# A change to a kernel

A Trainium2 kernel in raw Bass. Each change is traced through the code before it is run; then its result is given, and at the end why.

## The inputs

From the reference program:

~~~python
D_MODEL = 1024
BATCH = 1
SEQ = 512
DEPTH = 1
DEC_BATCH = 8
DEC_SEQ = 16
PAST_LEN = 512
CHUNK = 64
N_MEM = 256
EPS = 1e-6
GDN_HEADS = 4
GDN_DK = 128
GDN_DV = 128
GDN_CONV = 4
GDN_QK = GDN_HEADS * GDN_DK
GDN_V = GDN_HEADS * GDN_DV
GDN_CONV_DIM = 2 * GDN_QK + GDN_V
SC_DIM = 256
SC_GROUPS = 4
SC_CONV = 3
SB_HEADS = 4
SB_DH = 64
SB_W = SB_HEADS * SB_DH
SB_BLOCK = 128
D_MIX = GDN_V + SC_DIM + SB_W
IN_SIZES = (GDN_QK, GDN_QK, GDN_V, GDN_V, GDN_HEADS, GDN_HEADS,
            SC_DIM, SC_DIM, SC_DIM, SB_W, SB_W, SB_W)
D_IN = 2 * GDN_QK + 2 * GDN_V + 2 * GDN_HEADS + 3 * SC_DIM + 3 * SB_W
MEM_HEADS = 4
MEM_DH = 128
MEM_W = MEM_HEADS * MEM_DH
D_FF = 2816
FFN_CONV = 3
kernel_name = "hybrid_streaming_encoder_step"
F32 = jnp.float32
~~~

The reference program's inputs, by name, type and shape:

~~~text
x_prompt: float32 [1, 512, 1024]
x_sample: float32 [8, 16, 1024]
mem_prompt: float32 [1, 256, 1024]
state_gdn: float32 [1, 8, 4, 128, 128]
cache_gdn_conv: float32 [1, 8, 3, 1536]
cache_sc_conv: float32 [1, 8, 2, 256]
cache_sb_k: float32 [1, 8, 512, 4, 64]
cache_sb_v: float32 [1, 8, 512, 4, 64]
cache_mem_k: float32 [1, 8, 256, 4, 128]
cache_mem_v: float32 [1, 8, 256, 4, 128]
cache_ffn_conv: float32 [1, 8, 2, 2816]
norm_mix_g: float32 [1, 1024]
w_in: float32 [1, 1024, 3592]
gdn_conv_w: float32 [1, 4, 1536]
gdn_A_log: float32 [1, 4]
gdn_dt_bias: float32 [1, 4]
gdn_norm_g: float32 [1, 128]
sc_conv_w: float32 [1, 3, 256]
sc_norm_g: float32 [1, 256]
sb_norm_g: float32 [1, 256]
w_mix_out: float32 [1, 1024, 1024]
norm_mem_g: float32 [1, 1024]
mem_in_norm_g: float32 [1, 1024]
w_mq: float32 [1, 1024, 512]
w_mk: float32 [1, 1024, 512]
w_mv: float32 [1, 1024, 512]
mq_norm_g: float32 [1, 128]
mk_norm_g: float32 [1, 128]
w_mo: float32 [1, 512, 1024]
norm_ffn_g: float32 [1, 1024]
w_gate: float32 [1, 1024, 2816]
w_up: float32 [1, 1024, 2816]
ffn_conv_w: float32 [1, 3, 2816]
w_down: float32 [1, 2816, 1024]
~~~

## The kernel

This version passes the check below. Parts that the changes do not touch are left out, as marked.

~~~python
import concourse.bass as bass
from concourse import mybir
from contextlib import ExitStack
import math
F32 = mybir.dt.float32
F32R = mybir.dt.float32r
ALU = mybir.AluOpType
ACT = mybir.ActivationFunctionType
AX = mybir.AxisListType
P = 128
D_MODEL, SEQ, DEC_BATCH, DEC_SEQ, PAST_LEN = 1024, 512, 8, 16, 512
KD = D_MODEL // P
TOK = SEQ + DEC_BATCH * DEC_SEQ
PT = SEQ // P
NT = TOK // P
HALF = TOK // 2
N_MEM, EPS = 256, 1e-6
HEADS, DK = 4, 128
GDN_DIM = 3 * HEADS * DK
SC_DIM, SB_W, SB_DH = 256, 256, 64
# ... lines 21 to 27 left out
RMAX = 14.0
# ... lines 29 to 43 left out
EARLY = 1152
# ... lines 45 to 50 left out
CQ = R3 + 16 * TOK * 4
KT = CQ + 2 * TOK * 4
YB = KT + 2 * TOK * 4
TILE = 2048
# ... lines 55 to 61 left out
def hybrid_step(nc, A, O):
    ctx = ExitStack()
    with ctx:
        at_r5 = [R5]
        def at(name, shape, offset, dt=F32):
            return nc.alloc_sbuf_tensor_at(name, shape, dt, offset=offset)
# ... lines 68 to 76 left out
        def spread(ap, axis, shape):
            return ap.unsqueeze(axis).to_broadcast(shape)
# ... lines 79 to 82 left out
        scr = [at(f"scr{n}", [P, HEADS, P], R0 + 2048 * n) for n in range(10)]
# ... lines 84 to 89 left out
        SLOT = (EARLY, EARLY + 4096, EARLY + 8192, MEMV - 4096, RF, RF + 4096,
# ... lines 91 to 93 left out
        qbl = at("qbl", [P, 2, DEC_BATCH, 32], EARLY + 12288)
        ovs = [at(f"ovs{n}", [P, P], EARLY + 14336 + 512 * n) for n in range(2)]
        XT = [at(f"XT{n}", [P, HEADS, P], EARLY + TILE * n) for n in range(NT)]
        qkD = [at(f"qkD{n}", [P, HEADS, P], EARLY + TILE * (NT + n) if n < 2 else RF + TILE * (n - 2)) for n in range(NT)]
        LT = [at(f"LT{n}", [P, HEADS, P], R5 + TILE * n) for n in range(NT)]
        BT = TILE // 2
        XTb = [at(f"XTb{n}", [P, HEADS, BLOCK], R0 + TILE * (1, 1, 3, 3, 5)[n] + BT * (n % 2)) for n in range(NT)]
        Xb = [at(f"Xb{n}", [P, HEADS, BLOCK], MEMV - 4096 + BT * n if n < PT else R0 + TILE * 5 + BT) for n in range(NT)]
        lmb = [at(f"lmb{n}", [P, HEADS, BLOCK], MEMV + BT * n if n < PT else CQ + BT * (n - PT)) for n in range(LM_RING)]
        stS = at("stS", [P, DEC_BATCH, HEADS, P], R1 + 20480)
        stP = [at(f"stP{n}", [P, HEADS, P], R1 + 20480 + 16384 + 2048 * n) for n in range(2)]
        mkraw = [at(f"mkraw{n}", [P, 2, 512], R1 + 12288 + 4096 * n if n < 7 else EARLY) for n in range(DEC_BATCH)]
        kmT = [at(f"kmT{n}", [P, HEADS, N_MEM], EARLY + 4096 * n if n < 3 else R5 + 3328 + 4096 * (n - 3) if n < 5
                  else R1 + 4096 * (n - 5)) for n in range(DEC_BATCH)]
# ... lines 108 to 121 stand in the diff
        wraw = [at(f"wraw{n}", [P, BLK], R2 + BLK * 4 * n) for n in range(3)]
        wlo = [at(f"wlo{n}", [P, BLK], R2 + BLK * 4 * n, F32R) for n in range(3)]
        whi_gate = at("whi_gate", [P, BLK], EARLY + 4096, F32R)
        whi = [at(f"whi{n}", [P, BLK], R2 + BLK * 4 * (3 + n), F32R) for n in range(2)]
        qkvz = at("qkvz", [P, 16, TOK], R3)
        cq = at("cq", [P, 2, TOK], CQ)
# ... lines 128 to 131 left out
        sqx = [at(f"sqx{n}", [P, 2, TOK], EARLY + 5120 * n) for n in range(3)]
# ... lines 133 to 135 left out
        mrow = [at(f"mrow{n}", [P, D_MODEL], CQ + 4096 * n) for n in range(2)]
# ... lines 137 to 174 left out
        ident = keep("ident", [P, P])
        ones = keep("ones", [P, P])
        uptri = keep("uptri", [P, P])
        up16 = keep("up16", [P, P])
        same16 = keep("same16", [P, P])
# ... lines 180 to 211 left out
        beta = keep("beta", [P, NT, HEADS])
        gdec = keep("gdec", [P, NT, HEADS])
        gtmp = keep("gtmp", [P, 4, NT, HEADS])
        gcs = keep("gcs", [P, NT, 4, HEADS])
        lnr = keep("lnr", [P, NT, HEADS, 2])
        pick = keep("pick", [P, 64])
        ratio = keep("ratio", [P, NT, HEADS])
        gown = keep("gown", [P, HEADS, DEC_BATCH])
        kdec = keep("kdec", [P, NT, HEADS])
        bege = keep("bege", [P, NT, HEADS])
        etot = keep("etot", [P, NT, HEADS])
        etotS = keep("etotS", [P, HEADS, DEC_BATCH])
# ... lines 224 to 230 left out
        bank = [ctx.enter_context(nc.psum_tensor(f"bank{b}", [P, 512], F32)) for b in range(8)]
        bank_full = [sem(f"bank_full{b}") for b in range(8)]
        bank_free = [sem(f"bank_free{b}") for b in range(8)]
        w_loaded = [sem(f"w_loaded{n}") for n in range(3)]
        s = {n: sem(n) for n in (
# ... lines 236 to 242 stand in the diff
            "max_ready", "prob_ready", "om_hi", "qz_ready", "ffn_conv", "ffn_silu", "ahi_ready",
            "alo_ready", "out_sb", "out_mk", "out_mv", "out_rows", "out_frows", "out_pstate", "out_sstate",
            "quarters", "s_raw", "s_hi", "s_lo", *[f"t{n}_{k}" for n in ("raw", "hi", "lo") for k in ("gate", "up")],
            "rows_kept", "rows_back", "tap_ready", "out_y", "dve_chain", "act_chain", "pool_chain")}
        def flat(t):
            return t[:, :, :].rearrange("p a b -> p (a b)")
        def quad(b):
            return bank[b][:, :].rearrange("p (a b) -> p a b", a=4)
# ... lines 251 to 267 left out
        def tri(i):
            return uptri if i < PT else up16
# ... lines 270 to 280 left out
        def filled(eng, key):
            b, n = use[key]
            eng.wait_ge(bank_full[b], n)
            return b
        def evacuated(eng, key):
            b, n = use[key]
            eng.wait_ge(bank_free[b], n)
# ... lines 288 to 311 left out
        def cols(w, c0, n=256):
            blocks.append((w[:, c0:c0 + n].rearrange("(k p) c -> p k c", p=P), KD, n))
            return len(blocks) - 1
        def rows(w, k0, nk, c0):
            blocks.append((w[k0 * P:(k0 + nk) * P, c0:c0 + 512].rearrange("(k p) c -> p k c", p=P), nk, 512))
            return len(blocks) - 1
        B_CK = [rows(A["w_in"], k, 4, CKCOL) for k in (0, 4)]
        B_CQ = cols(A["w_in"], SCOL + 3 * SC_DIM)
        B_SC, B_SX = [cols(A["w_in"], SCOL + SC_DIM * n) for n in (1, 2)]
        B_QKV = [cols(A["w_in"], 256 * n) for n in range(6)]
        B_Z = [cols(A["w_in"], 256 * n) for n in (6, 7)]
        B_SB = cols(A["w_in"], SCOL)
        B_OUT = [[rows(A["w_mix_out"], k, 4, 512 * h) for k in (4, 0)] for h in range(2)]
        B_MK = [rows(A["w_mk"], k, 4, 0) for k in (0, 4)]
        B_MQ = [cols(A["w_mq"], 256 * n) for n in range(2)]
        B_MV = [rows(A["w_mv"], k, 4, 0) for k in (0, 4)]
        B_MO = [[rows(A["w_mo"], 0, 4, 512 * h)] for h in range(2)]
        B_GU = [(cols(A["w_gate"], 256 * n), cols(A["w_up"], 256 * n)) for n in range(FT // 2)]
        B_DN = [[rows(A["w_down"], k, min(4, FT - k), 512 * h) for k in range(0, FT, 4)] for h in range(2)]
# ... lines 331 to 336 stand in the diff
                return whi_gate[:, :].rearrange("p (k c) -> p k c", k=nk)
            return t[i % len(t)][:, 0:nk * n].rearrange("p (k c) -> p k c", k=nk)
        NI = 20
# ... lines 340 to 342 left out
        GN = (4, 5, 6, 7, 0, 1, 2, 3)
        UNITS = [(name, i, c, h) for name, i in [("sC", B_SC), ("sx", B_SX)] + [(("qkv", n), b) for n, b in enumerate(B_QKV)]
                 for c in range(2) for h in range(2)]
        EVENTS = NI + 3
# ... lines 347 to 359 left out
        def _(pe):
            T = nc.tensor
            def take(key, long=False, at=None):
                at = "long" if long else at or ring[0]
                b = rings[at][ring_at[at] % len(rings[at])]
                ring_at[at] += 1
                turns[b] += 1
                use[key] = (b, turns[b])
                if turns[b] > 1:
                    pe.wait_ge(bank_free[b], turns[b] - 1)
                return b
            def done(ins, key):
                ins.then_inc(bank_full[use[key][0]], 1)
            def step(ins, key):
# ... lines 374 to 425 left out
            def fill():
                unit(*next(fills), at="few")
# ... lines 428 to 656 left out
            for u, (name, i, c, h) in enumerate(UNITS):
# ... lines 658 to 675 left out
                    turn_values(back)
                if valued is not None:
                    values(valued)
# ... lines 679 to 694 stand in the diff
                    b = take((name, i))
                    for h in range(HEADS):
# ... lines 697 to 720 stand in the diff
                if n < len(LM_ORDER):
                    l, i = LM_ORDER[n]
                    pe.wait_ge(s["lm_ready"], n + 1)
# ... lines 724 to 1106 left out
        def _(sp):
            D = sp.dma_start
            def load_w(i):
                if i >= 3:
                    passed(sp, i - 3)
                D(wv(wraw, i), blocks[i][0]).then_inc(w_loaded[i % 3], 16)
            D(gains[:, :, :], A["gains"]).then_inc(s["gains_loaded"], 16)
            D(wv(wraw, 0)[:, 0:2, :], blocks[0][0][:, 0:2, :]).then_inc(s["w_first"], 16)
            for p in range(X_PARTS):
                if p == 1:
                    D(wv(wraw, 0)[:, 2:4, :], blocks[0][0][:, 2:4, :]).then_inc(w_loaded[0], 16)
                D(xT[:, 2 * p:2 * p + 2, :], A["xT"][:, 2 * p:2 * p + 2, :]).then_inc(s[f"x_loaded{p}"], 16)
            load_w(1)
            D(lanes[:, :], A["lanes"]).then_inc(s["small_loaded"], 16)
            load_w(2)
            D(mrow[0][:, :], A["mem_prompt"][0:P, :]).then_inc(s["mrow_loaded"], 16)
            D(mrow[1][:, :], A["mem_prompt"][P:2 * P, :]).then_inc(s["mrow_loaded"], 16)
            def load_mem_k(bt):
                D(kmT[bt][:, :, :], A["cache_mem_k"][bt]).then_inc(s[f"k_cache_loaded{bt}"], 16)
            def load_k(bt):
                D(kTs[bt][:, :, :], A["cache_sb_k"][bt]).then_inc(s[f"k_cache_loaded{bt}"], 16)
            def load_v(bt):
                D(vraw[bt][:, :, :], A["cache_sb_v"][bt].rearrange("(j p) c -> p j c", p=P)).then_inc(s[f"v_cache_loaded{bt}"], 16)
            for i in range(3, B_OUT[0][0]):
# ... lines 1131 to 1141 left out
                if i == B_QKV[3]:
                    for x in range(2):
                        filled(sp, ("z", N_S + x, 1))
                        for bt in (4 + 2 * x, 5 + 2 * x):
                            load_k(bt)
                if i == B_QKV[4]:
                    for x in range(2):
                        filled(sp, ("ov", N_S + x))
                        for bt in (4 + 2 * x, 5 + 2 * x):
                            load_v(bt)
                if i == B_QKV[1]:
                    for t in range(NT):
                        evacuated(sp, ("ck", 0, t))
                    for col, name in ((0, "sb_k"), (256, "sb_v")):
                        D(O["p_" + name].rearrange("(t p) c -> p t c", p=P), ckv[:, 0:PT, col:col + 256])\
                            .then_inc(s["out_sb"], 16)
                        D(O["s_" + name], ckv[:, PT, col:col + 256]).then_inc(s["out_sb"], 16)
# ... lines 1159 to 1166 stand in the diff
            load_w(B_OUT[1][0])
            filled(sp, ("o", PT - 1))
            evacuated(sp, ("dS", PT - 1))
            D(xres[:, 0:PT, :], A["x_prompt"].rearrange("(t p) c -> p t c", p=P)).then_inc(s["xres_loaded"], 16)
            D(xres[:, PT, :], A["x_sample"]).then_inc(s["xres_loaded"], 16)
            D(O["p_gdn_state"].rearrange("h k v -> k h v"), stP[(PT - 1) % 2][:, :, :]).then_inc(s["out_pstate"], 16)
            for h in range(HEADS):
                for g in range(2):
                    evacuated(sp, ("dSs", h, g))
            for bt in range(DEC_BATCH):
                D(O["s_gdn_state"][bt].rearrange("h k v -> k h v"), stS[:, bt, :, :]).then_inc(s["out_sstate"], 16)
            D(memT[:, :, :], A["memT"]).then_inc(s["memT_loaded"], 16)
            load_mem_k(2)
            load_w(B_OUT[1][1])
            sp.wait_ge(s["ylo_ready"], 8)
            D(gmem[:, :], A["norm_mem_g"].partition_broadcast(P)).then_inc(s["gm_loaded"], 16)
            D(flanes[:, :], A["flanes"]).then_inc(s["f_loaded"], 16)
            for bt in (3, 4):
                load_mem_k(bt)
            for i in range(B_MK[0], B_MO[0][0] + 1):
                load_w(i)
                if i == B_MQ[1]:
                    D(gffn[:, :], A["norm_ffn_g"].partition_broadcast(P)).then_inc(s["gm_loaded"], 16)
                    for t in range(2):
                        evacuated(sp, ("mk", 0, t))
                    D(O["p_mem_k"].rearrange("(t p) c -> p t c", p=P), mkout[:, :, :]).then_inc(s["out_mk"], 16)
# ... lines 1193 to 1208 left out
            D(O["p_mem_v"].rearrange("(t p) c -> p t c", p=P), memv[:, :, :]).then_inc(s["out_mv"], 16)
# ... lines 1210 to 1212 left out
            for i in range(B_GU[0][1], B_DN[0][0] + 2):
                if i == B_GU[1][1]:
# ... lines 1215 to 1217 left out
                    D(kept, xres[:, :, :]).then_inc(s["rows_kept"], 16)
                load_w(i)
            sp.wait_ge(s["ffn_conv"], FT)
            D(O["ffn_conv"], fcst[:, :, :]).then_inc(s["out_frows"], 16)
            for i in range(B_DN[0][0] + 2, NB):
                load_w(i)
                if i == B_DN[0][0] + 2:
                    passed(sp, ("dn", 0, LEAD - 1))
                    sp.wait_ge(s["rows_kept"], 16)
                    D(xres[:, :, :], kept).then_inc(s["rows_back"], 16)
            for half in range(2):
                for t in range(NT):
# ... lines 1230 to 1232 left out
                    D(dst, xres[:, t, c]).then_inc(s["out_y"], 16)
            for name, n in (("out_sb", 4), ("out_mk", 1), ("out_mv", 1), ("out_rows", 2), ("out_frows", 1),
                            ("out_pstate", 1), ("out_sstate", DEC_BATCH), ("out_y", 2 * NT)):
                sp.wait_ge(s[name], 16 * n)
        @block.gpsimd
        def _(pool):
            G = nc.gpsimd
            chain = [0]
            def link(ins):
                chain[0] += 1
                ins.then_inc(s["pool_chain"], 1)
                pool.wait_ge(s["pool_chain"], chain[0])
# ... lines 1245 to 1247 left out
            G.memset(ones[:, :], 1.0).then_inc(s["ones_ready"], 1)
# ... lines 1249 to 1259 left out
            G.tensor_tensor(add4[:, :], add4[:, :], ident[:, 96:104], ALU.add).then_inc(s["add4_ready"], 1)
# ... lines 1261 to 1302 left out
            for l in range(LEVELS):
                up = lmask[:, l + 1, :] if l < LEVELS - 1 else uptri[:, :]
                link(G.tensor_tensor(lmask[:, l, :], up, lmask[:, l, :], ALU.subtract))
            link(G.tensor_copy(lmask[lower, 0:LEVELS - 1, upper], lmask[lower, 0:LEVELS - 1, lower]))
            link(G.tensor_copy(bident[upper, :], ident[upper, upper]))
            link(G.tensor_copy(bident[lower, :], ident[lower, lower]))
            link(G.tensor_tensor(newi[:, 0:P], same16[:, :], up16[:, :], ALU.subtract))
            for q in range(1, 8):
                link(G.tensor_tensor(newi[:, 0:16], newi[:, 0:16], newi[:, 16 * q:16 * q + 16], ALU.add))
            link(G.tensor_copy(newm[0:64, 96:112], newi[0:64, 0:16]))
            link(G.tensor_copy(newm[64:P, 112:128], newi[64:P, 0:16]))
            G.tensor_scalar(newi[:, :], newm[:, :], -1.0, 1.0, ALU.mult, ALU.add).then_inc(s["consts"], 1)
            past = [n for n in range(NI) if not is_sample(n)]
            for n in past:
                evacuated(pool, ("z", n, 0))
                for t, v in ((att_a, 0.0), (att_m, 1.0)):
                    own = t[n % DEEP][:, 512:640]
                    ins = sel(out=own, in_=own, compare_op=ALU.is_ge, fill=v, base=-1, pattern=[[-1, P]], channel_multiplier=1)
                ins.then_inc(s["past_ready"], 1)
            def decays(i):
# ... lines 1323 to 1359 stand in the diff
                level_mask(n)
                if n == 15:
                    for j in range(NT):
# ... lines 1363 to 1367 left out
            for i in B_OUT[0]:
                cut_lo(i)
            evacuated(pool, ("vn", PT))
            for h in range(HEADS):
                if h >= 2:
                    filled(pool, ("dSs", h - 2, 1))
                G.tensor_tensor(vmask[h % 2][:, :, :], spread(smp_vn[:, h, :], 1, [P, DEC_BATCH, P]),
                                spread(own8[:, :], 2, [P, DEC_BATCH, P]), ALU.mult).then_inc(s["vm_ready"], 1)
# ... lines 1376 to 1391 left out
            def weight_sums(kind, j):
# ... lines 1393 to 1397 left out
                G.tensor_tensor(corner(w, 0, 1), corner(w, 1, 1), corner(w, 0, 1), ALU.subtract).then_inc(s["traw_" + kind], 1)
                pool.wait_ge(s["traw_" + kind], 2 * seventh(kind, j) - 1)
                link(G.tensor_tensor(t[:, 1], corner(w, 1, 1), t[:, 0], ALU.subtract))
                G.tensor_tensor(t[:, 2], corner(w, 1, 0), t[:, 1], ALU.subtract).then_inc(s["traw_" + kind], 1)
# ... lines 1402 to 1406 left out
        def _(act_e):
# ... lines 1408 to 1410 left out
            def link(ins):
                chain[0] += 1
                ins.then_inc(s["act_chain"], 1)
                e.wait_ge(s["act_chain"], chain[0])
# ... lines 1415 to 1427 left out
            def rstd(col, n=1, width=D_MODEL, sem="rstd_ready"):
                link(V(stat[:, 1, col:col + n], stat[:, 0, col:col + n], ACT.Ln, bias=epsc[:, :], scale=1.0 / width))
                V(stat[:, 2, col:col + n], stat[:, 1, col:col + n], ACT.Exp, scale=-0.5).then_inc(s[sem], 1)
# ... lines 1431 to 1438 left out
            def token_hi(p):
                e.wait_ge(s[f"x_loaded{p}"], 16)
                for k in (2 * p, 2 * p + 1):
                    V(xhi[:, k, :], xT[:, k, :], ACT.Copy, scale=gains[:, 0, k:k + 1]).then_inc(s["xhi_ready"], 1)
# ... lines 1443 to 1463 left out
            V(rx[:, :], rx[:, :], ACT.Exp, scale=-0.5).then_inc(s["rx_ready"], 1)
# ... lines 1465 to 1470 left out
            for t in range(NT):
                b = filled(e, ("ck", 0, t))
                V(ckv[:, t, :], bank[b][:, :], ACT.Copy, scale=rcol[:, t:t + 1]).then_inc(bank_free[b], 1)
# ... lines 1474 to 1499 left out
            scale = SB_DH ** -0.5
            def sb_in(n):
# ... lines 1502 to 1509 left out
                for g, (c0, c1) in enumerate(((640 - w, 640),) if kind == "p" else ((0, 512), (512, 640))):
# ... lines 1511 to 1513 left out
                    V(att_m[n % DEEP][:, c0:c1], z, ACT.Sigmoid, scale=-scale).then_inc(bank_free[b], 1)
# ... lines 1515 to 1592 left out
                if u == SUMS_AT:
                    to_sbuf(sumrow, [("l2", h) for h in range(2)])
            cut_hi(B_Z[1])
            z_out(0)
# ... lines 1597 to 1610 stand in the diff
            link(V(gtmp[:, 1], gtmp[:, 3], ACT.Abs))
            link(V(gtmp[:, 1], gtmp[:, 1], ACT.Exp, scale=-1.0))
            V(gtmp[:, 1], gtmp[:, 1], ACT.Ln, bias=ones[:, 0:1])
            V(nA[:, :], alog[:, :], ACT.Exp).then_inc(s["gates_act"], 1)
# ... lines 1615 to 1626 stand in the diff
                for g in range(2):
# ... lines 1628 to 1649 stand in the diff
                if i == 3:
                    cut_hi(B_SB)
            cut_hi(B_OUT[0][0])
            for n, (l, i) in enumerate(LM_ORDER):
# ... lines 1654 to 1667 left out
            for i in range(PT):
                b = filled(e, ("Y", LEVELS - 1, i))
                V(Xb[i][lower, :, :], packed(b)[lower, :, :], ACT.Copy, scale=-1.0).then_inc(bank_free[b], 1)
# ... lines 1671 to 1682 left out
            def vn_part(i):
                b = filled(e, ("vn", i))
                V((smp_vn if i == PT else scr[8 + i % 2])[:, :, :], quad(b), ACT.Copy).then_inc(bank_free[b], 1)
            def o_part(i):
                b = filled(e, ("o", i) if i < PT else ("oT", 0))
                V(qkvz[:, 0:HEADS, i * P:(i + 1) * P], quad(b), ACT.Copy).then_inc(bank_free[b], 1)
            def group_rms(n):
                if n >= 2:
                    e.wait_ge(s["y_ready"], n - 1)
                for h in range(2):
                    b = filled(e, ("gn", n, h))
                    V(rG[n % 2][:, h * HALF:(h + 1) * HALF], bank[b][:, 0:HALF], ACT.Ln, bias=epsc[:, :],
                      scale=1.0 / (DK if GN[n] < 4 else SB_DH)).then_inc(bank_free[b], 1)
                evacuated(e, ("gn", n, 1))
                V(rG[n % 2][:, :], rG[n % 2][:, :], ACT.Exp, scale=-0.5).then_inc(s["rf_ready"], 1)
# ... lines 1698 to 1703 left out
            for i in range(PT):
# ... lines 1705 to 1711 left out
                elif i == 1:
                    b = filled(e, ("o", PT))
                    V(smp_o[:, :, :], quad(b), ACT.Copy).then_inc(bank_free[b], 1)
# ... lines 1715 to 1763 left out
            for t in range(2):
                b = filled(e, ("memkT", t))
                V(memkT[:, :, t * P:(t + 1) * P], quad(b), ACT.Copy).then_inc(bank_free[b], 1)
# ... lines 1767 to 1773 left out
            V(qscale[:, 1], qscale[:, 0], ACT.Exp, scale=-0.5).then_inc(s["qroot_ready"], 1)
# ... lines 1775 to 1792 left out
            def om_part(i):
                b = filled(e, ("om", i))
                V(omhi[:, :, i * P:(i + 1) * P], quad(b), ACT.Copy).then_inc(s["om_hi"], 1)
# ... lines 1796 to 1821 left out
            V(oms[:, :, :], quad(b), ACT.Copy).then_inc(bank_free[b], 1)
# ... lines 1823 to 1841 left out
            def first_tap(ct):
# ... lines 1843 to 1849 left out
                V(out[:, SEQ:TOK].rearrange("p (b t) -> p b t", b=DEC_BATCH), conv_s(t)[:, :, first:first + DEC_SEQ],
                  ACT.Copy, scale=w).then_inc(s["tap_ready"], 1)
# ... lines 1852 to 1905 left out
        def _(dve):
            V = nc.vector
            chain = [0]
            def link(ins):
                chain[0] += 1
                ins.then_inc(s["dve_chain"], 1)
                dve.wait_ge(s["dve_chain"], chain[0])
# ... lines 1913 to 1932 left out
            def hidden_lo(k):
                dve.wait_ge(s["hhi_ready"], k + 1)
                V.tensor_tensor(hlo[:, k, :], xT[:, k, :], hhi[:, k, :].bitcast(F32), ALU.subtract).then_inc(s["hlo_ready"], 1)
            def token_lo(k):
                dve.wait_ge(s["xhi_ready"], k + 1)
                V.scalar_tensor_tensor(out=xlo[:, k, :], in0=xT[:, k, :], scalar=gains[:, 0, k:k + 1],
                                       in1=xhi[:, k, :].bitcast(F32), op0=ALU.mult, op1=ALU.subtract).then_inc(s["xlo_ready"], 1)
# ... lines 1940 to 2050 left out
            def weights(n):
# ... lines 2052 to 2066 left out
                link(V.tensor_tensor_scan(mr, mr, ones[:, 0:1].to_broadcast([P, w]), 1.0, ALU.mult, ALU.mult))
                V.tensor_tensor(a[:, 640 - w:640], a[:, 640 - w:640], m[:, 641 - w:641], ALU.mult)\
                    .then_inc(s["A_ready"], 1)
            def beta_decay():
                dve.wait_ge(s["gates_act"], 2)
                link(V.tensor_scalar(gtmp[:, 0], gtmp[:, 0], 1.0, None, ALU.add))
                V.reciprocal(beta[:, :, :], gtmp[:, 0])
                link(V.tensor_scalar(gtmp[:, 2], gtmp[:, 3], 0.0, None, ALU.max))
                link(V.tensor_tensor(gtmp[:, 2], gtmp[:, 2], gtmp[:, 1], ALU.add))
                link(V.scalar_tensor_tensor(out=gdec[:, :, :], in0=gtmp[:, 2], scalar=-1.0,
                                            in1=spread(nA[:, :], 1, [P, NT, HEADS]), op0=ALU.mult, op1=ALU.mult))
                V.tensor_tensor(gown[:, :, :], spread(gdec[:, PT, :], 2, [P, HEADS, DEC_BATCH]),
                                spread(own8[:, :], 1, [P, HEADS, DEC_BATCH]), ALU.mult).then_inc(s["gates"], 1)
            def log_norms():
                evacuated(dve, ("norms", 0))
# ... lines 2082 to 2090 stand in the diff
                    cut_lo(i + 1)
                if u == 1:
                    b = filled(dve, ("gates", 2))
                    V.tensor_copy(flat(gba), bank[b][:, 0:8 * NT]).then_inc(bank_free[b], 1)
                    evacuated(dve, ("gates", 2))
                    V.tensor_tensor(gtmp[:, 3], gba[:, :, 4:8], spread(dtb[:, :], 1, [P, NT, HEADS]), ALU.add)\
                        .then_inc(s["gates_act"], 1)
# ... lines 2098 to 2101 left out
                if u in EVENT_AT and EVENT_AT[u] < NI:
                    weights(EVENT_AT[u])
                if h == 1 and ct >= 1:
                    silu(ct - 1)
            cut_lo(B_Z[1])
# ... lines 2107 to 2159 stand in the diff
                    cut_lo(B_SB)
                if i >= 1:
                    turn_blocks(i - 1)
            def vk_part(i):
                b = filled(dve, ("Vt", i))
                slots = (smp_v, smp_kb, smp_kd) if i == PT else (scr[i % 2], scr[2 + i % 2], scr[4 + i % 2])
                if 2 <= i < PT:
                    filled(dve, ("dS", i - 2))
                V.tensor_tensor(slots[0][:, :, :], quad(b), spread(beta[:, i, :], 2, [P, HEADS, P]), ALU.mult)\
                    .then_inc(bank_free[b], 1)
                b = filled(dve, ("Kt", i))
                V.tensor_tensor(slots[1][:, :, :], quad(b), spread(bege[:, i, :], 2, [P, HEADS, P]), ALU.mult)\
                    .then_inc(s["kd_ready"], 1)
                V.tensor_tensor(slots[2][:, :, :], quad(b), spread(kdec[:, i, :], 2, [P, HEADS, P]), ALU.mult)\
                    .then_inc(bank_free[b], 1)
            for n, (l, i) in enumerate(LM_ORDER):
# ... lines 2176 to 2182 left out
                if l < last_level(i):
                    V.tensor_tensor(XTb[i][:, :, :], XTb[i][:, :, :], packed(b), ALU.subtract).then_inc(bank_free[b], 1)
# ... lines 2185 to 2226 left out
            for i in range(PT):
                b = filled(dve, ("dS", i))
                if i == 0:
                    V.tensor_copy(stP[0][:, :, :], quad(b)).then_inc(bank_free[b], 1)
# ... lines 2231 to 2257 left out
            def add_res(name, half, t):
                b = filled(dve, (name, half, t))
                c = slice(512 * half, 512 * half + 512)
                V.tensor_tensor(xres[:, t, c], xres[:, t, c], bank[b][:, :], ALU.add).then_inc(bank_free[b], 1)
# ... lines 2262 to 2323 left out
            def om_part(i):
# ... lines 2325 to 2327 left out
                V.tensor_tensor(omlo[:, :, c], quad(b), omhi[:, :, c].bitcast(F32), ALU.subtract).then_inc(bank_free[b], 1)
# ... lines 2329 to 2384 left out
            def act_lo(n):
# ... lines 2386 to 2388 left out
                V.tensor_tensor(lo, act[:, k, :], hi.bitcast(F32), ALU.subtract).then_inc(s["alo_ready"], 1)
            def token_sums():
# ... lines 2391 to 2403 left out
                V.tensor_tensor(raw[3], x(0, 1), raw[1], ALU.subtract).then_inc(s["s_raw"], 4)
# ... lines 2405 to 2409 left out
            def weight_sums(kind, j):
# ... lines 2411 to 2417 left out
                V.tensor_tensor(corner(w, 0, 1), corner(w, 1, 1), corner(w, 0, 1), ALU.subtract).then_inc(s["traw_" + kind], 1)
                dve.wait_ge(s["traw_" + kind], 2 * seventh(kind, j) - 1)
                link(V.tensor_tensor(t[:, 1], corner(w, 1, 1), t[:, 0], ALU.subtract))
                V.tensor_tensor(t[:, 2], corner(w, 1, 0), t[:, 1], ALU.subtract).then_inc(s["traw_" + kind], 1)
# ... lines 2422 to 2561 left out
def _rows(a, first):
# ... lines 2563 to 2565 left out
def kernel(**inputs):
# ... lines 2567 to 2573 left out
    for name, a in given.items():
        arrays[f"in_{name}"] = _np.ascontiguousarray(a)
        A[name] = nc.dram_tensor(f"in_{name}", a.shape, F32, kind="ExternalInput").ap()
# ... lines 2577 to 2586 left out
~~~

## The check

Each version is built for the chip and then run in the instruction-level simulator with its race detector on. The run must end, and the outputs must be finite and agree with the reference within bounds. A version can fail by a data race, a semaphore race, a deadlock, NaN or inf, wrong values, a read of memory that it has not written, or a refusal by the build. The simulator fills memory that was never written with NaN and refuses most reads of bytes that still belong to an earlier tile.

## Change 1, to the kernel above

~~~diff
--- before.py
+++ after.py
@@ -108,14 +108,14 @@
         vmask = [at(f"vmask{n}", [P, DEC_BATCH, P], R5 + 4096 * n) for n in range(2)]
         apart_q, apart_w = [at("apart_q", [P, 2, HEADS, P], R1), at("apart_w", [P, 2, HEADS, P], R1 + 2 * TILE)]
         smp_vn, smp_o = [at(f"smp{n}", [P, HEADS, P], R1 + TILE * (4 + n)) for n in range(2)]
-        rsrc = [[at(f"rsrc{n}{m}", [P, HEADS, P], CQ + TILE * (2 * n + m)) for m in range(2)] for n in range(2)]
+        rowb = [[at(f"rowb{n}{m}", [P, HEADS, P], CQ + TILE * (2 * n + m)) for m in range(2)] for n in range(2)]
+        rowcopy = at("rowcopy", [P, P], EARLY)
         sqG = [at(f"sqG{n}", [P, TOK], CQ + TOK * 4 * n) for n in range(2)]
         rG = [at(f"rG{n}", [P, TOK], KT + TOK * 4 * n) for n in range(2)]
         mxhi = at("mxhi", [P, KD, TOK], R3 + 4 * TOK * 4, F32R)
         mxlo = at("mxlo", [P, KD, TOK], R1, F32R)
         sqA = [at(f"sqA{n}", [P, TOK], EARLY + 2560 * n if n < 4 else RF + 2560 * (n - 4) if n < 7 else SLOT[3]) for n in range(8)]
         sumrow = at("sumrow", [P, TOK], EARLY + 4 * 2560)
-        qdiag = [at(f"qdiag{n}", [P, HEADS, P], EARLY + TILE * n) for n in range(2)]
         gT = at("gT", [P, TOK], YB)
         sqM = [at(f"sqM{n}", [P, TOK], R3 + 30720 + 2560 * n) for n in range(HEADS)]
         qrow = at("qrow", [P, TOK], R3 + 30720 + 2560 * HEADS)
@@ -236,7 +236,7 @@
             "eps_ready", "ident_ready", "consts", "small_loaded", "gains_loaded", "w_first", "w_first_lo", *[f"x_loaded{n}" for n in range(X_PARTS)], "ones_ready", "xhi_ready", "xlo_ready", "sqx_ready", "sqs_ready", "rx_ready",
             "hf_ready", "hhi_ready", "hlo_ready", "mrow_loaded", "memT_loaded", "mem_hi", "mem_lo", "mk_rstd", "pz_ready", "rstd_ready", "xn_ready", "h_hi_ready",
             "w_hi_ready", "w_lo_ready", "w_lo_dve", "w8_ready", "add4_ready", "kstep", "conv_done", "cq_zeros", "sig_ready", "silu_done", "sq_ready",
-            "l2_ready", "ratio_act", "ratio_ready", "decay_row", "decay_src", "beta_src", "gates", "gates_act", "dif_ready", "dt_ready", "dtu_ready", "small_exp",
+            "l2_ready", "ratio_act", "ratio_ready", "gates", "gates_act", "rows_out", *[f"{k}_rows{n}" for k in ("decay", "step") for n in range(2)], "dif_ready", "dt_ready", "dtu_ready", "er_ready", "small_exp",
             "lt_ready", "xt0_ready", "xb_ready", "xt_zero", "lb_ready", "lm_ready", "kd_ready", *[f"v_cache_loaded{n}" for n in range(DEC_BATCH)],
             *[f"k_cache_loaded{n}" for n in range(DEC_BATCH)], "yb_ready", "apart_zero", "apart_ready", "A_ready", "q_blocks", "past_ready", "st_loaded", "vm_ready", "sqf_ready", "rf_ready", "y_ready",
             "yhi_ready", "ylo_ready", "xres_loaded", "gm_loaded", "f_loaded", "qroot_ready", "qscale_ready",
@@ -331,6 +331,11 @@
         NB = len(blocks)
         SEVEN_BLOCKS = {gu_block(kind, j): (kind, j) for kind in SEVEN for j in SEVEN[kind]}
         kept = nc.dram_tensor("kept_rows", (P, NT, D_MODEL), F32).ap()
+        ROW_GROUPS = ((0, 16), (32, 36), (64, 84))
+        token_rows_dram = nc.dram_tensor("token_rows", (84 * P,), F32).ap()
+        def token_rows(kind, i):
+            r = 64 + HEADS * i if kind == "step" else HEADS * i if i < PT else 32
+            return token_rows_dram[r * P:(r + HEADS) * P].partition_broadcast(P)
         def wv(t, i):
             _, nk, n = blocks[i]
             if t is whi and i == B_GU[0][0]:
@@ -679,16 +684,26 @@
                 if scored is not None:
                     scores(scored)
             ring[0] = "gdn"
-            def decay_rows(i):
-                b = take(("gcol", i))
-                T.matmul(bank[b][:, 0:4], (uptri if i < PT else up16)[:, :], gdec[:, i, :], start=True, stop=True)
-                if i == PT:
-                    T.matmul(bank[b][:, 8:8 + HEADS * DEC_BATCH], ones[:, :], flat(gown), start=True, stop=True)
-                done(T.matmul(bank[b][:, 4:8], (ones if i < PT else same16)[:, :], gdec[:, i, :],
-                              start=True, stop=True), ("gcol", i))
-                pe.wait_ge(s["decay_src"], i + 1)
-                b = take(("grow", i))
-                done(T.matmul(bank[b][:, :], ones[:, :], flat(rsrc[i % 2][0]), start=True, stop=True), ("grow", i))
+            def token_columns():
+                b = take(("gcol", 0))
+                o = bank[b]
+                prompt = gdec[:, 0:PT, :].rearrange("p t h -> p (t h)")
+                T.matmul(o[:, 0:16], uptri[:, :], prompt, start=True, stop=True)
+                T.matmul(o[:, 16:20], up16[:, :], gdec[:, PT, :], start=True, stop=True)
+                T.matmul(o[:, 20:36], ones[:, :], prompt, start=True, stop=True)
+                T.matmul(o[:, 36:40], same16[:, :], gdec[:, PT, :], start=True, stop=True)
+                done(T.matmul(o[:, 40:40 + HEADS * DEC_BATCH], ones[:, :], flat(gown), start=True, stop=True), ("gcol", 0))
+            def rows_of_tokens():
+                pe.wait_ge(s["l2_ready"], 1)
+                b = take(("rows", 0))
+                o = bank[b]
+                query = lnr[:, :, :, :].rearrange("p t h e -> p (t h) e")[:, :, 0]
+                T.matmul(o[0:16, 0:P], gdec[:, 0:PT, :].rearrange("p t h -> p (t h)"), uptri[:, :], start=True, stop=False)
+                T.matmul(o[0:16, 0:P], query[:, 0:16], ident[:, :], start=False, stop=True)
+                T.matmul(o[32:36, 0:P], gdec[:, PT, :], up16[:, :], start=True, stop=False)
+                T.matmul(o[32:36, 0:P], query[:, 16:20], ident[:, :], start=False, stop=True)
+                pe.wait_ge(s["ratio_ready"], 1)
+                done(T.matmul(o[64:84, 0:P], flat(ratio), ident[:, :], start=True, stop=True), ("rows", 0))
             def key_products(i):
                 tt = slice(i * P, (i + 1) * P)
                 for name, f0 in (("kk", 4), ("qk", 0)):
@@ -697,24 +712,16 @@
                         ins = T.matmul(bank[b][:, h * P:(h + 1) * P], qkvz[:, 4 + h, tt], qkvz[:, f0 + h, tt],
                                        start=True, stop=True)
                     done(ins, (name, i))
-            def beta_rows(i):
-                pe.wait_ge(s["beta_src"], i + 1)
-                b = take(("brow", i))
-                done(T.matmul(bank[b][:, :], ones[:, :], flat(rsrc[i % 2][1]), start=True, stop=True), ("brow", i))
-            for n in range(4):
+            for n in range(3):
                 fill()
             pe.wait_ge(s["gates"], 1)
-            decay_rows(0)
+            rows_of_tokens()
+            token_columns()
+            fill()
             for i in range(NT):
                 if i > 0:
                     fill()
-                else:
-                    key_products(0)
-                if i + 1 < NT:
-                    decay_rows(i + 1)
-                if i > 0:
-                    key_products(i)
-                beta_rows(i)
+                key_products(i)
             pe.wait_ge(s["silu_done"], 12)
             def level_products(n):
                 y = dx = None
@@ -1159,8 +1166,25 @@
             sp.wait_ge(s["conv_done"], 14)
             D(O["gdn_conv"], cst[:, :, :]).then_inc(s["out_rows"], 16)
             D(O["sc_conv"], scst[:, :, :]).then_inc(s["out_rows"], 16)
-            for i in B_OUT[0]:
-                load_w(i)
+            def load_rows(i):
+                if i >= 2:
+                    sp.wait_ge(s["er_ready"], i - 1)
+                    sp.wait_ge(s["dif_ready"], i - 1)
+                D(flat(rowb[i % 2][0]), token_rows("decay", i)).then_inc(s[f"decay_rows{i % 2}"], 16)
+                if i >= 2:
+                    sp.wait_ge(s["dtu_ready"], i - 1)
+                D(flat(rowb[i % 2][1]), token_rows("step", i)).then_inc(s[f"step_rows{i % 2}"], 16)
+            evacuated(sp, ("rows", 0))
+            for r0, r1 in ROW_GROUPS:
+                D(token_rows_dram[r0 * P:r1 * P].rearrange("(r c) -> r c", c=P), rowcopy[r0:r1, :]).then_inc(s["rows_out"], 16)
+            sp.wait_ge(s["rows_out"], 16 * len(ROW_GROUPS))
+            filled(sp, ("z", NI - 1, 0))
+            load_rows(0)
+            load_rows(1)
+            load_w(B_OUT[0][0])
+            for i in range(2, NT):
+                load_rows(i)
+            load_w(B_OUT[0][1])
             passed(sp, B_SB)
             for bt in range(DEC_BATCH):
                 D(stS[:, bt, :, :], A["state_gdn"][bt].rearrange("h k v -> k h v")).then_inc(s["st_loaded"], 16)
@@ -1323,37 +1347,29 @@
                 pool.wait_ge(s["dt_ready"], i + 1)
                 if i >= 2:
                     pool.wait_ge(s["lt_ready"], i - 1)
-                G.tensor_tensor(scr[8 + i % 2][:, :, :], scr[4 + i % 2][:, :, :],
-                                spread(tri(i)[:, :], 1, [P, HEADS, P]), ALU.mult).then_inc(s["dtu_ready"], 1)
+                link(G.tensor_tensor(scr[8 + i % 2][:, :, :], scr[4 + i % 2][:, :, :],
+                                     spread(tri(i)[:, :], 1, [P, HEADS, P]), ALU.mult))
+                pool.wait_ge(s[f"step_rows{i % 2}"], 16 * (i // 2 + 1))
+                G.tensor_tensor(scr[2 * (i % 2)][:, :, :], scr[8 + i % 2][:, :, :], rowb[i % 2][1][:, :, :],
+                                ALU.mult).then_inc(s["dtu_ready"], 1)
             def level_mask(n):
                 l, i = LM_ORDER[n]
                 if n >= LM_RING:
                     filled(pool, ("Y",) + LM_ORDER[n - LM_RING])
                 G.tensor_tensor(lmb[n % LM_RING][:, :, :], LTb[i][:, :, :], spread(lmask[:, l, upper], 1, [P, HEADS, BLOCK]),
                                 ALU.mult).then_inc(s["lm_ready"], 1)
-            def beta_source(i):
-                if i >= 2:
-                    filled(pool, ("brow", i - 2))
-                G.tensor_tensor(rsrc[i % 2][1][:, :, :], spread(ident[:, :], 1, [P, HEADS, P]),
-                                spread(ratio[:, i, :], 2, [P, HEADS, P]), ALU.mult).then_inc(s["beta_src"], 1)
-            pool.wait_ge(s["ratio_ready"], 1)
-            filled(pool, ("z", NI - 1, 0))
-            beta_source(0)
-            beta_source(1)
             decays(0)
             for i in range(NT):
                 if i + 1 < NT:
                     decays(i + 1)
                 else:
-                    filled(pool, ("brow", PT))
+                    pool.wait_ge(s["er_ready"], NT)
                     for n in range(PT, PT + 2):
                         level_mask(n)
                 pool.wait_ge(s["lb_ready"], i + 1)
                 link(G.tensor_tensor(XTb[i][:, :, :], LTb[i][:, :, :], spread(lmask[:, 0, upper], 1, [P, HEADS, BLOCK]), ALU.mult))
                 G.tensor_tensor(XTb[i][:, :, :], spread(bident[:, :], 1, [P, HEADS, BLOCK]), XTb[i][:, :, :], ALU.subtract)\
                     .then_inc(s["xt0_ready"], 1)
-                if i + 2 < NT:
-                    beta_source(i + 2)
                 if i < PT:
                     level_mask(i)
             for n in range(PT + 2, len(LM_ORDER)):
@@ -1597,14 +1613,6 @@
             gate(11)
             to_yc(1)
             e.preload_act_table_set(LN_EXP)
-            def decay_source(i):
-                if i >= 2:
-                    filled(e, ("grow", i - 2))
-                for h in range(HEADS):
-                    V(rsrc[i % 2][0][:, h, :], tri(i)[:, :], ACT.Copy, scale=gdec[:, i, h:h + 1])
-                for h in range(HEADS):
-                    ins = V(qdiag[i % 2][:, h, :], ident[:, :], ACT.Copy, scale=lnr[:, i, h, 0:1])
-                ins.then_inc(s["decay_row"], 1)
             evacuated(e, ("gates", 2))
             e.wait_ge(s["gates_act"], 1)
             V(gtmp[:, 0], gba[:, :, 0:4], ACT.Exp, scale=-1.0)
@@ -1615,12 +1623,18 @@
             b = filled(e, ("norms", 0))
             V(lnr[:, :, :, :].rearrange("p t h e -> p (t h e)"), bank[b][:, 0:8 * NT], ACT.Ln, bias=epsc[:, :]).then_inc(bank_free[b], 1)
             z_out(1)
-            e.wait_ge(s["gates"], 1)
-            filled(e, ("z", NI - 1, 0))
             e.wait_ge(s["l2_ready"], 1)
-            decay_source(0)
             V(ratio[:, :, :], ratio[:, :, :], ACT.Exp, scale=-0.5).then_inc(s["ratio_act"], 1)
-            decay_source(1)
+            b = filled(e, ("rows", 0))
+            for r0, r1 in ROW_GROUPS:
+                ins = V(rowcopy[r0:r1, :], bank[b][r0:r1, 0:P], ACT.Copy)
+            ins.then_inc(bank_free[b], 1)
+            evacuated(e, ("rows", 0))
+            evacuated(e, ("gcol", 0))
+            V(kdec[:, :, :], gcs[:, :, 2, :], ACT.Exp)
+            V(bege[:, :, :], gcs[:, :, 3, :], ACT.Exp)
+            V(etot[:, 0:PT, :], gcs[:, 0:PT, 1, :], ACT.Exp)
+            V(etotS[:, :, :], etotS[:, :, :], ACT.Exp).then_inc(s["small_exp"], 1)
             z_out(2)
             def blocks_out(i):
                 e.wait_ge(s["lt_ready"], i + 1)
@@ -1628,22 +1642,11 @@
                     ins = V(LTb[i][half64(g), :, :], LT[i][half64(g), :, half64(g)], ACT.Copy)
                 ins.then_inc(s["lb_ready"], 1)
             for i in range(NT):
-                evacuated(e, ("gcol", i))
-                V(kdec[:, i, :], gcs[:, i, 2, :], ACT.Exp)
-                V(bege[:, i, :], gcs[:, i, 3, :], ACT.Exp)
-                if i < PT:
-                    ins = V(etot[:, i, :], gcs[:, i, 1, :], ACT.Exp)
-                else:
-                    ins = V(etotS[:, :, :], etotS[:, :, :], ACT.Exp)
-                ins.then_inc(s["small_exp"], 1)
                 e.wait_ge(s["dif_ready"], i + 1)
                 V(scr[4 + i % 2][:, :, :], scr[4 + i % 2][:, :, :], ACT.Exp).then_inc(s["dt_ready"], 1)
                 if i >= 2:
                     e.wait_ge(s["lt_ready"], i - 1)
-                b = filled(e, ("grow", i))
-                V(scr[6 + i % 2][:, :, :], quad(b), ACT.Exp).then_inc(bank_free[b], 1)
-                if i + 2 < NT:
-                    decay_source(i + 2)
+                V(scr[6 + i % 2][:, :, :], rowb[i % 2][0][:, :, :], ACT.Exp).then_inc(s["er_ready"], 1)
                 z_out(3 + i)
                 if i >= 1:
                     blocks_out(i - 1)
@@ -2082,9 +2085,6 @@
                 link(V.tensor_tensor(ratio[:, :, :], lnr[:, :, :, 1], lnr[:, :, :, 0], ALU.subtract))
                 V.tensor_scalar(lnr[:, :, :, 0], lnr[:, :, :, 0], -0.5, -0.5 * math.log(DK), ALU.mult, ALU.add)
                 V.tensor_scalar(lnr[:, :, :, 1], lnr[:, :, :, 1], -0.5, None, ALU.mult).then_inc(s["l2_ready"], 1)
-            def query_norm(i):
-                dve.wait_ge(s["decay_row"], i + 1)
-                V.tensor_tensor(rsrc[i % 2][0][:, :, :], rsrc[i % 2][0][:, :, :], qdiag[i % 2][:, :, :], ALU.add)                    .then_inc(s["decay_src"], 1)
             for u, (name, i, c, h) in enumerate(UNITS):
                 ct = (u - 8) // 2
                 if c == 0 and h == 0:
@@ -2107,53 +2107,48 @@
             silu(11)
             beta_decay()
             log_norms()
-            query_norm(0)
             dve.wait_ge(s["ratio_act"], 1)
             V.scalar_tensor_tensor(out=ratio[:, :, :], in0=ratio[:, :, :], scalar=DK ** 0.5, in1=beta[:, :, :],
                                    op0=ALU.mult, op1=ALU.mult).then_inc(s["ratio_ready"], 1)
-            query_norm(1)
             dve.wait_ge(s["out_sb"], 64)
             passed(dve, ("av", NI - 1))
+            def token_columns():
+                b = filled(dve, ("gcol", 0))
+                cols = bank[b][:, 0:4 * NT].rearrange("p (t h) -> p t h", h=HEADS)
+                ends_ = bank[b][:, 4 * NT:8 * NT].rearrange("p (t h) -> p t h", h=HEADS)
+                link(V.tensor_tensor(gcs[:, :, 0, :], cols, lnr[:, :, :, 1], ALU.subtract))
+                V.tensor_tensor(gcs[:, :, 3, :], cols, lnr[:, :, :, 1], ALU.add)
+                V.tensor_tensor(gcs[:, :, 2, :], ends_, gcs[:, :, 0, :], ALU.subtract)
+                V.tensor_copy(gcs[:, 0:PT, 1, :], ends_[:, 0:PT, :])
+                V.tensor_copy(flat(etotS), bank[b][:, 8 * NT:8 * NT + HEADS * DEC_BATCH]).then_inc(bank_free[b], 1)
             def decay_part(i):
-                b = filled(dve, ("gcol", i))
-                link(V.tensor_tensor(gcs[:, i, 0, :], bank[b][:, 0:4], lnr[:, i, :, 1], ALU.subtract))
-                V.tensor_tensor(gcs[:, i, 3, :], bank[b][:, 0:4], lnr[:, i, :, 1], ALU.add)
-                V.tensor_tensor(gcs[:, i, 2, :], bank[b][:, 4:8], gcs[:, i, 0, :], ALU.subtract)
-                if i < PT:
-                    ins = V.tensor_copy(gcs[:, i, 1, :], bank[b][:, 4:8])
-                else:
-                    ins = V.tensor_copy(flat(etotS), bank[b][:, 8:8 + HEADS * DEC_BATCH])
-                ins.then_inc(bank_free[b], 1)
-                b = filled(dve, ("grow", i))
+                dve.wait_ge(s[f"decay_rows{i % 2}"], 16 * (i // 2 + 1))
                 if i >= 2:
                     dve.wait_ge(s["dtu_ready"], i - 1)
                 for h in range(HEADS):
-                    ins = V.tensor_scalar(scr[4 + i % 2][:, h, :], bank[b][:, h * P:(h + 1) * P], gcs[:, i, 0, h:h + 1], RMAX,
+                    ins = V.tensor_scalar(scr[4 + i % 2][:, h, :], rowb[i % 2][0][:, h, :], gcs[:, i, 0, h:h + 1], RMAX,
                                           ALU.subtract, ALU.min)
                 ins.then_inc(s["dif_ready"], 1)
             def turn_blocks(i, first=True):
                 if first:
                     dve.wait_ge(s["xt0_ready"], i + 1)
                 V.transpose(flat(Xb[i]), flat(XTb[i])).then_inc(s["xb_ready"], 1)
+            token_columns()
             decay_part(0)
             for i in range(NT):
                 tt = slice(i * P, (i + 1) * P)
                 if i + 1 < NT:
                     decay_part(i + 1)
-                dve.wait_ge(s["small_exp"], i + 1)
-                V.tensor_tensor(bege[:, i, :], bege[:, i, :], beta[:, i, :], ALU.mult)
+                if i == 0:
+                    dve.wait_ge(s["small_exp"], 1)
+                    V.tensor_tensor(bege[:, :, :], bege[:, :, :], beta[:, :, :], ALU.mult)
                 dve.wait_ge(s["dtu_ready"], i + 1)
                 d = scr[8 + i % 2][:, :, :]
                 b = filled(dve, ("qk", i))
                 V.tensor_tensor(qkD[i][:, :, :], quad(b), d, ALU.mult).then_inc(bank_free[b], 1)
                 b = filled(dve, ("kk", i))
-                V.tensor_tensor(LT[i][:, :, :], quad(b), d, ALU.mult).then_inc(bank_free[b], 1)
-                if i + 2 < NT:
-                    query_norm(i + 2)
-                evacuated(dve, ("kk", i))
-                b = filled(dve, ("brow", i))
-                V.tensor_tensor(LT[i][:, :, :], LT[i][:, :, :], quad(b), ALU.mult).then_inc(bank_free[b], 1)
-                evacuated(dve, ("grow", i))
+                V.tensor_tensor(LT[i][:, :, :], quad(b), scr[2 * (i % 2)][:, :, :], ALU.mult).then_inc(bank_free[b], 1)
+                dve.wait_ge(s["er_ready"], i + 1)
                 er = scr[6 + i % 2]
                 V.tensor_tensor(qkvz[:, 0:HEADS, tt], qkvz[:, 0:HEADS, tt], er[:, :, :], ALU.mult).then_inc(s["lt_ready"], 1)
                 if i == 3:
~~~

### Trace

1. The hunks, in order.
- Tensors: `rsrc` becomes `rowb` (CQ + TILE·(2n+m), same bytes); `rowcopy` [P,P] is new at EARLY; `qdiag` goes.
- Semaphores: `rows_out`, `decay_rows0/1`, `step_rows0/1`, `er_ready` added; `decay_row`, `decay_src`, `beta_src` removed.
- DRAM: `token_rows_dram` of 84·P, `ROW_GROUPS`, `token_rows`.
- PE: `token_columns` (bank "gcol" 0, columns 0:72) and `rows_of_tokens` (bank "rows", partitions 0:16, 32:36, 64:84); three fills, not four, before `gates`.
- SP: three stores of `rowcopy`, `load_rows(0..4)`, interleaved with `load_w`.
- Pool: `decays` gains a product into `scr[2*(i%2)]`; `beta_source` goes.
- ACT: `decay_source` goes; `rowcopy` copies; whole-tensor Exps; `er_ready`.
- DVE: `query_norm` goes; `token_columns`; `decay_part` reads `rowb`; a single product into `LT[i]`.

2. Row indices. NT = 5, PT = 4. Decay rows: r = 0, 4, 8, 12 for i = 0..3, and 32 for i = 4; step rows: r = 64, 68, …, 80, ending at 84. All lie inside the three written groups. Rows 16:32 and 36:64 of DRAM are never read. Each load is 512 floats broadcast, matching `flat(rowb)`. The indices agree.

3. Values. `o[0:16]` = gdecᵀ·uptri plus queryᵀ·ident: row (t,h), column c holds the cumulative decay at token c plus the query log-norm of token c. The old `ones`·(`tri`·gdec + `qdiag`) gave the same sum on every partition. `o[64:84]` = ratioᵀ matches the old "brow". The outputs start at partitions 0, 32, 64, and each group closes before the next `start=True`; the Trainium skill, "PSUM — Partial Sum Buffer", makes groups in different quadrants of a bank independent. In `token_columns`, `cols` is 0:20, `ends_` 20:40, `etotS` 40:72, as written by PE. The arithmetic is preserved.

4. Deadlock on the new chain? PE's `rows_of_tokens` needs `l2_ready` and `ratio_ready`. DVE raises `l2_ready` in `log_norms` after ACT evacuates "norms"; ACT then raises `ratio_act`; DVE raises `ratio_ready`. "norms" must be filled before PE's wait on `l2_ready`; the `fills` list is left out. ACT's `z_out(1)` comes before the ratio Exp, so it must be within PE's first three fills; unseen. DVE's `out_sb` 64 and ("av", 19) come from earlier phases. SP: `load_rows(2)` needs `er_ready` 1, `dif_ready` 1, `dtu_ready` 1, which come from rows 0, already issued. `load_w(B_OUT[0][0])` sits before `load_rows(2)` and calls `passed(sp, i - 3)`; B_OUT[0][0] follows B_SB, B_Z[1], B_Z[0], so i − 3 is B_Z[0], consumed by PE's fills, an earlier block than those awaiting trip 3's `cut_hi(B_SB)`. `load_w(B_OUT[0][1])` comes after all rows. No cycle appears in the printed lines.

5. Counts on the DMA semaphores. `decay_rows0` receives loads i = 0, 2, 4; waits are 16, 32, 48. Load 2 is issued after `dif_ready` ≥ 1, which follows DVE's wait at 16; load 4 after `dif_ready` ≥ 3. `step_rows0` load 2 follows `dtu_ready` ≥ 1, after Pool's wait at 16. One DMA is in flight per semaphore. `rows_out` is waited at the full 48. Closed by those waits.

6. `rowb` write-after-read. `rowb[i%2][0]` is read by DVE (`dif_ready`) and ACT (`er_ready`); both are waited at i − 1 before reuse. ACT's read follows `dif_ready` ≥ i+1, which follows the load. The first loads follow `filled(sp, ("z", NI - 1, 0))`, the wait the old writers of these bytes had. `lmb[4]`, `lmb[5]` at CQ + 0..2048 alias `rowb[0][0]`, last loaded for i = 4; Pool writes them after `er_ready` ≥ 5, which follows `dif_ready` 5. Ordered.

7. `rowcopy` against `XT[0]`: both at EARLY, `rowcopy` 512 bytes per partition. Earlier tenants were overwritten by `qdiag[0]` at about this point under `gates`, `l2_ready` and ("z", 19, 0); ACT drops the z wait but now follows PE's "rows", later in PE's program than "z". The later tenant `XT[0]` has its writers left out; the semaphore list holds `xt_zero`, whose producer is not printed. If it follows anything downstream of `decay_part(0)`, it is ordered after `rows_out`. Not decidable from the printed lines.

8. The new use of `scr[0]` and `scr[2]` (R0 + 0, R0 + 4096). `XTb` sits at tiles 1, 1, 3, 3, 5 and `Xb[4]` at tile 5, so tiles 0 and 2 are clear of them. Pool writes `scr[2*(i%2)]` after `lt_ready` ≥ i − 1 for i ≥ 2; DVE reads it in the `LT` product, the instruction just before the one that raises `lt_ready`, on a strict FIFO queue; the same pattern covers `scr[8+…]` in the kernel above, and the read precedes the signal in stream order. Later `vk_part` writes `scr[0..3]` on DVE after these reads. For i = 0, 1 Pool writes after `dt_ready`, as for `scr[8]`; it follows DVE's `passed(dve, ("av", NI - 1))`. But `XTb[4]` at tile 5 + 0 aliases `scr[5]`: last read by Pool in `decays(3)`, written by Pool at trip 4, with `link` now between. Fine.

9. Removed wait `evacuated(dve, ("kk", i))`. It ordered the first `LT` write before the second. Now ACT reads `LT[i]` after `lt_ready`, raised by the next DVE instruction; previously the same relation held between the last `LT` write and `lt_ready`, with the signal on a later instruction of the same in-order queue. Unchanged in form.

10. Same-engine read-after-write on DVE for `gcs[:, :, 0, :]`: written with `link`, so `decay_part`'s pointer scalar read is ordered. `flat(ratio)` on PE follows `ratio_ready`. `query` follows `l2_ready`, raised by the instruction after the `lnr[...,0]` write. `bege *= beta` follows `small_exp` 1; its reader in `vk_part` comes after many DVE waits. ACT's `evacuated(e, ("gcol", 0))` covers all `gcs` writes, the increment being last.

11. `small_exp` now reaches 1, not 5. Any consumer in the left-out lines waiting for i+1 would hang; `kdec`, `etot` are read on DVE, which waited itself, so the only printed wait is the altered one.

12. Write-after-read on `scr[4+i%2]`: DVE waits `dtu_ready` ≥ i − 1, raised after the linked read. `scr[6+i%2]`: ACT waits `lt_ready` ≥ i − 1. `scr[8+…]`: Pool's wait on `lt_ready` ≥ i − 1 is unchanged. All held.

13. Legality. ACT copies start at partitions 0, 32, 64 with 16, 4, 20 partitions; the DVE ops each have one PSUM input; Pool touches SBUF only; DMAs issue from SP without cast. The stationary `query` has an element step of 2, a plain step along the partition. `LT` product: one PSUM, one SBUF input. Bank rings: fewer takes in ring "gdn", each evacuated once ("rows" by ACT, "gcol" by DVE).

14. Weighing. No certain fault arises from the printed lines. The riskiest new access is the DRAM round trip with reuse of `rowb`, closed by `sp.wait_ge(s["rows_out"], 16 * len(ROW_GROUPS))` and the `er_ready`, `dif_ready`, `dtu_ready` waits in `load_rows`. The residual risks are a race on EARLY between the `rowcopy` stores and an unseen writer of `XT[0]`, and a hang from the shortened run of fills. The version is expected to pass.

Verdict before the run: it passes the check (chance of passing: 66 in 100).

### Result

The version passed the check. It also gave the right result on a Trainium2 chip.

## Why change 1 passed

A near version read memory that it had not written, or went out of bounds:

~~~text
RuntimeError: Attempt to read data for sbuf tensor rowcopy_159 (id: 116) accessed memory that's potentially conflicting with
  - sqA0_166 (line 67, 
~~~

From that version to this one:

~~~diff
--- before.py
+++ after.py
@@ -332,9 +332,9 @@
         SEVEN_BLOCKS = {gu_block(kind, j): (kind, j) for kind in SEVEN for j in SEVEN[kind]}
         kept = nc.dram_tensor("kept_rows", (P, NT, D_MODEL), F32).ap()
-        ROWS = 84
-        rows_kept_dram = nc.dram_tensor("token_rows", (ROWS * P,), F32).ap()
+        ROW_GROUPS = ((0, 16), (32, 36), (64, 84))
+        token_rows_dram = nc.dram_tensor("token_rows", (84 * P,), F32).ap()
         def token_rows(kind, i):
             r = 64 + HEADS * i if kind == "step" else HEADS * i if i < PT else 32
-            return rows_kept_dram[r * P:(r + HEADS) * P].partition_broadcast(P)
+            return token_rows_dram[r * P:(r + HEADS) * P].partition_broadcast(P)
         def wv(t, i):
             _, nk, n = blocks[i]
@@ -1176,6 +1176,7 @@
                 D(flat(rowb[i % 2][1]), token_rows("step", i)).then_inc(s[f"step_rows{i % 2}"], 16)
             evacuated(sp, ("rows", 0))
-            D(rows_kept_dram.rearrange("(r c) -> r c", c=P), rowcopy[0:ROWS, :]).then_inc(s["rows_out"], 16)
-            sp.wait_ge(s["rows_out"], 16)
+            for r0, r1 in ROW_GROUPS:
+                D(token_rows_dram[r0 * P:r1 * P].rearrange("(r c) -> r c", c=P), rowcopy[r0:r1, :]).then_inc(s["rows_out"], 16)
+            sp.wait_ge(s["rows_out"], 16 * len(ROW_GROUPS))
             filled(sp, ("z", NI - 1, 0))
             load_rows(0)
@@ -1626,6 +1627,6 @@
             V(ratio[:, :, :], ratio[:, :, :], ACT.Exp, scale=-0.5).then_inc(s["ratio_act"], 1)
             b = filled(e, ("rows", 0))
-            for r in (slice(0, 16), slice(32, 36), slice(64, ROWS)):
-                ins = V(rowcopy[r, :], bank[b][r, 0:P], ACT.Copy)
+            for r0, r1 in ROW_GROUPS:
+                ins = V(rowcopy[r0:r1, :], bank[b][r0:r1, 0:P], ACT.Copy)
             ins.then_inc(bank_free[b], 1)
             evacuated(e, ("rows", 0))
~~~

The exposed spot is the store of `rowcopy` to DRAM. `rowcopy` takes 512 bytes per partition at EARLY, inside the bytes of `sqA[0]` (EARLY + 0, 2560 bytes). ACT writes only partitions 0:16, 32:36 and 64:84, 40 in all, because PE fills only those in bank "rows".

The deciding rule is the simulator's, as the message shows for `rowcopy`: most reads of bytes that still belong to an earlier tile are refused. The near version issued one DMA from `rowcopy[0:ROWS, :]` with `ROWS = 84`. That also read partitions 16:32 and 36:64, 44 partitions not written under the name `rowcopy`. The message names `rowcopy_159` against `sqA0_166`. It does not name the instruction, but `rowcopy` is new in this change, so the diffs print every use of it, and the store is its only reader: the refused read is that DMA.

The passing version drives both the ACT copies and the stores from `ROW_GROUPS`: `rowcopy[r0:r1, :]` is read exactly where it was written, and `sp.wait_ge(s["rows_out"], 16 * len(ROW_GROUPS))` waits for the full 48 before any load. `token_rows` reads rows 0:16, 32:36 and 64:84 only, so the DRAM gaps stay unread. On a chip the near version would likely have stored stale bytes that nothing reads; not run.

The trace in hindsight. Step 2 came closest: it matched the DRAM reads to the three groups, but no step checked that the stores read only the 40 written partitions of `rowcopy`, where the near version failed. Step 5's "One DMA is in flight per semaphore" is false for `rows_out`: three are, safe because the wait is 48. Step 13's "the DVE ops each have one PSUM input" is false for `decay_part`, which now has none. Steps 4, 7 and 11 rested on left-out lines (`fills`, the writers of `XT[0]`, the readers of `etot`). The pass settles them for the simulator: no hang from three fills or `small_exp`, no race at EARLY.

To carry over. When a new staging tile placed over an older tile's bytes is written only in some partition ranges, check that each DMA or instruction reading it covers those ranges alone, and that the semaphore wait equals 16 times the number of DMAs.
